# A change to a kernel

A Trainium2 kernel in Tile. Each change is traced through the code before it is run; then its result is given, and at the end why.

## The inputs

From the reference program:

~~~python
D_MODEL = 1024
BATCH = 1
SEQ = 1024
DEPTH = 1
GRID_W = 64
CTX_LEN = 256
HG_HEADS = 4
HG_DK = 128
HG_DV = 128
HG_KEY = HG_HEADS * HG_DK
HG_VAL = HG_HEADS * HG_DV
HG_CHUNK = 64
ATT_HEADS = 8
ATT_KV_HEADS = 2
ATT_HEAD_DIM = 64
ATT_GROUPS = ATT_HEADS // ATT_KV_HEADS
ATT_Q = ATT_HEADS * ATT_HEAD_DIM
ATT_KV = ATT_KV_HEADS * ATT_HEAD_DIM
Q_BLOCK = 128
ROPE_AXIS_DIM = ATT_HEAD_DIM // 2
ROPE_THETA = 10000.0
N_EXPERTS = 16
EC_CAPACITY_FACTOR = 2
EXPERT_FF = 1024
IN_SPLITS = (HG_KEY, HG_KEY, HG_KEY, HG_VAL, HG_VAL, ATT_Q, ATT_KV, ATT_KV, D_MODEL, D_MODEL)
IN_COLS = 3 * HG_KEY + 2 * HG_VAL + ATT_Q + 2 * ATT_KV + 2 * D_MODEL
N_MOD = 6
NORM_EPS = 1e-6
kernel_name = "hybrid_hgrn2_gqa_ec_moe_diffusion_layer"
_drawn_inputs = setup_inputs
def setup_inputs(seed: int = 0) -> dict:
    key = jax.random.key(seed)
    ks = jax.random.split(key, 24)
    n = jax.random.normal
    f32 = jnp.float32
    d = D_MODEL
    return {
        "x": n(ks[0], (BATCH, SEQ, d), f32),
        "c": n(ks[1], (BATCH, d), f32),
        "ctx": n(ks[2], (BATCH, CTX_LEN, d), f32),
        "c_ctx": n(ks[3], (d,), f32),
        "w_mod": n(ks[4], (DEPTH, d, N_MOD * d), f32) * (0.5 * d ** -0.5),
        "b_mod": n(ks[5], (DEPTH, N_MOD * d), f32) * 0.02,
        "norm1_g": 1.0 + 0.1 * n(ks[6], (DEPTH, d), f32),
        "norm2_g": 1.0 + 0.1 * n(ks[7], (DEPTH, d), f32),
        "w_in": n(ks[8], (DEPTH, d, IN_COLS), f32) * d ** -0.5,
        "hg_lb_logits": 0.5 * n(ks[9], (2, DEPTH + 1, HG_KEY), f32),
        "hg_norm_g": 1.0 + 0.1 * n(ks[10], (DEPTH, HG_VAL), f32),
        "q_norm_g": 1.0 + 0.1 * n(ks[11], (DEPTH, ATT_HEAD_DIM), f32),
        "k_norm_g": 1.0 + 0.1 * n(ks[12], (DEPTH, ATT_HEAD_DIM), f32),
        "w_branch_a": n(ks[13], (DEPTH, HG_VAL, d), f32) * HG_VAL ** -0.5,
        "w_branch_b": n(ks[14], (DEPTH, ATT_Q, d), f32) * ATT_Q ** -0.5,
        "w_out": n(ks[15], (DEPTH, d, d), f32) * d ** -0.5,
        "w_router": n(ks[16], (DEPTH, d, N_EXPERTS), f32) * d ** -0.5,
        "w_exp_gate": n(ks[17], (DEPTH, N_EXPERTS, d, EXPERT_FF), f32) * d ** -0.5,
        "w_exp_up": n(ks[18], (DEPTH, N_EXPERTS, d, EXPERT_FF), f32) * d ** -0.5,
        "w_exp_down": n(ks[19], (DEPTH, N_EXPERTS, EXPERT_FF, d), f32) * EXPERT_FF ** -0.5,
        "final_norm_g": 1.0 + 0.1 * n(ks[20], (d,), f32),
    }
def setup_inputs(seed=0):
    import zlib
    import numpy as np
    out = dict(_drawn_inputs(seed))
    spreads = {}
    factors = {'ctx': 8.0,
     'c_ctx': 5.05,
     'b_mod': 4.09,
     'norm2_g': 3.033,
     'hg_norm_g': 4.665,
     'q_norm_g': 8.0,
     'k_norm_g': 8.0}
    for name, (base, spread) in spreads.items():
        noise = np.random.default_rng([zlib.crc32(name.encode()), seed]).standard_normal(out[name].shape)
        drawn = base * np.exp(spread * noise) if base else spread * noise
        out[name] = __import__('jax').numpy.asarray(drawn.astype(out[name].dtype))
    for name, factor in factors.items():
        out[name] = (out[name] * factor).astype(out[name].dtype)
    return out
~~~

## The kernel

This version passes the check below. Parts that the changes do not touch are left out, as marked.

~~~python
from contextlib import ExitStack
import numpy as np
from collections import deque
import concourse.bass as bass
import concourse.tile as tile
from concourse import mybir
F32 = mybir.dt.float32
F32R = mybir.dt.float32r
BF = mybir.dt.bfloat16
I32 = mybir.dt.int32
U8 = mybir.dt.uint8
U16 = mybir.dt.uint16
AF = mybir.ActivationFunctionType
OP = mybir.AluOpType
AX = mybir.AxisListType
PSUM = bass.MemoryType.PSUM
DRAM = bass.MemoryType.DRAM
D = 1024
T = 1024
CT = 256
TT = T + CT
EPS = 1e-6
def view(t, off, dims):
    a = t if isinstance(t, bass.AP) else t[:]
    return bass.AP(tensor=a.tensor, offset=a.offset + off, ap=[list(a.ap[0])] + [list(d) for d in dims])
def dram(a, off, dims):
    return bass.AP(tensor=a.tensor, offset=a.offset + off, ap=[list(d) for d in dims])
def layer(tc, A, out):
    nc = tc.nc
    with ExitStack() as top:
        top.enter_context(tc.manual_schedule(engines={mybir.EngineType.PE}))
        _layer(tc, nc, top, A, out)
def _layer(tc, nc, top, A, out):
# ... lines 34 to 48 left out
    def staged(emit_to, n, dst, p, eng=None):
        x = stg.tile([128, 512], F32, name="stg", tag="stg")
        with tc.high_priority(offset=SH[0]):
# ... lines 52 to 54 left out
    nc.sync.dma_start(ident, A["c_ident"])
# ... lines 56 to 68 left out
    def split(hi, lo, src, eng=None):
        nc.scalar.copy(hi, src)
        (eng or nc.vector).tensor_tensor(lo, src, hi.bitcast(F32), op=OP.subtract)
    CM = 0.4
    class Fill:
# ... lines 74 to 76 left out
        def add(self, name, gen):
            self.q.append((name, gen))
        def step(self):
            name, gen = self.q[0]
            c = next(gen, None)
            if c is None:
                self.q.pop(0)
# ... lines 84 to 101 left out
    class Stream:
        def __init__(self):
            self.specs, self.got, self.n = [], [], 0
        def load(self, n):
            while len(self.got) <= min(n, len(self.specs) - 1):
                self.got.append([wload(*a) for a in self.specs[len(self.got)]])
# ... lines 108 to 115 left out
    def wload(src, kt, ncols, rowlen, off, hl=None):
        raw = wp.tile([128, 2048], F32, name="raw", tag="raw", bufs=1)
        if not hl:
            hl = [wp.tile([128, 2048], F32R, name="w" + x, tag="w%s%d" % (x, nw[0] % 2)) for x in ("hi", "lo")]
            nw[0] += 1
        hi, lo = hl
        f = lambda t: t.rearrange("p (k c) -> p k c", k=kt)
        nc.sync.dma_start(f(raw), dram(src, off, [[rowlen, 128], [128 * rowlen, kt], [1, ncols]]))
        split(f(hi), f(lo), f(raw))
        return f(hi), f(lo)
    def mm3(*a, **kw):
        for _ in mm3g(*a, **kw):
            pass
    def mm3g(p, a, b, nk, first=True, last=True):
        for k in range(nk):
            s, e = first and k == 0, last and k == nk - 1
# ... lines 132 to 137 left out
    ws.specs = [[(A["w_in"], 8, 256, W_IN, c)] for c in order]
    ws.specs += [[(A[n], 4, 512, 1024, c * 512)] for n in ("w_branch_a", "w_branch_b") for c in range(2)]
    ws.specs += [[(A["w_out"], 8, 256, 1024, c * 256)] for c in range(2)]
    hxp = top.enter_context(ExitStack())
    hx_pool = hxp.enter_context(mkpool(name="hx", bufs=1))
    HX = [[hx_pool.tile([128, 8, 512], F32R, name="hx", tag=f"hx0{i}") for i in range(2)]]
# ... lines 144 to 155 left out
    def natural(hi, lo, emit, tiles):
        n = hi.shape[2]
        for t in tiles:
# ... lines 159 to 161 left out
            yield from mm3g(p[:, :n], (lambda k: h[0][:, k, o:o + 128], lambda k: h[1][:, k, o:o + 128]),
                            (lambda k: hi[:, k], lambda k: lo[:, k]), 8)
            emit(t, p[:, :n])
            fill.flushed()
    def transposed(hi, lo, m, emit, ctx, halves=(0, 1)):
        c = slice(m * 128, (m + 1) * 128)
        for h, n, g in ([(HC, CT, 0)] if ctx else []) + [(HX[i], 512, CT + 512 * i) for i in halves]:
            p = pjt()
            yield from mm3g(p[:, :n], (lambda k: hi[:, k, c], lambda k: lo[:, k, c]),
# ... lines 171 to 173 left out
    def dense(gen):
        for _ in gen:
# ... lines 176 to 185 left out
    with ExitStack() as st:
        pool = st.enter_context(mkpool("right", name="pre", bufs=1))
        ps = st.enter_context(mkpool(name="preps", bufs=1, space=PSUM))
        cc = pool.tile([16, 128], F32, name="cc")
        nc.sync.dma_start(cc[:8], A["c"].rearrange("a (k p) -> (a k) p", p=128))
        nc.sync.dma_start(cc[8:], A["c_ctx"].rearrange("(k p) -> k p", p=128))
        X = {}
        def xload(t):
            X[t] = pool.tile([128, D], F32, name="xt", tag="xt", bufs=4)
            nc.sync.dma_start(X[t], A["ctx"][0, t * 128:(t + 1) * 128] if t < 2 else A["x"][0, (t - 2) * 128:(t - 1) * 128])
# ... lines 196 to 198 left out
        for k in range(8):
            w = wp.tile([128, 2048], F32, name="wm", tag=("whi0", "wlo0", "whi1", "wlo1")[k % 4])
            nc.sync.dma_start(w, dram(A["w_mod"], k * 128 * 6144, [[6144, 128], [1, 2048]]))
            wm.append(w)
# ... lines 203 to 206 left out
        nc.scalar.dma_start(n1, A["norm1_g"].rearrange("a (k p) -> (a k) p", p=128))
        bm = pool.tile([16, 128], F32, name="bm")
        nc.scalar.dma_start(bm, A["b_mod"][0, :2048].rearrange("(k p) -> k p", p=128))
        mf = pool.tile([128, 7, 128], F32, name="mf", tag="xnc")
        nc.gpsimd.dma_start(mf, A["c_masks"])
# ... lines 212 to 215 left out
        pt = ps.tile([128, 512], F32, name="ptm", tag="tp", bufs=2)
# ... lines 217 to 226 left out
        def normalise(t):
            ss = pool.tile([128, 1], F32, name="ss", bufs=3)
            scr = pool.tile([128, D], F32, name="scr", tag="scr", bufs=2)
            nc.scalar.activation(scr, X[t], AF.Square, accum_out=ss)
            r = rsqrt(pool, ss, 1, 1.0 / D, "rx")
# ... lines 232 to 236 left out
        def transpose_in(t, dst, o):
            for g in range(2):
                pt = ps.tile([128, 512], F32, name="ptx", tag="tp", bufs=2)
# ... lines 240 to 242 left out
        pm = [ps.tile([4, 512], F32, name=f"pm{j}") for j in range(4)]
# ... lines 244 to 262 left out
        HX.append([hx_pool.tile([128, 8, 512], F32R, name="hx", tag=f"hx1{i}") for i in range(2)])
# ... lines 264 to 270 left out
        pc = ps.tile([128, 512], F32, name="ptc", tag="tp", bufs=2)
# ... lines 272 to 305 left out
    def gain_rows(rows, n):
        nc.scalar.dma_start(rows[:, 0], dram(A[n], 0, [[0, 128], [1, 64]]))
        for a in range(2):
            for f in range(2):
                nc.scalar.dma_start(rows[:, 1, a * 32 + f * 16:a * 32 + f * 16 + 16],
                                    dram(A[n], a * 32 + 16 - f * 16, [[0, 128], [1, 16]]))
# ... lines 312 to 314 left out
    with ExitStack() as st:
# ... lines 316 to 318 left out
        nc.scalar.dma_start(lg, A["hg_lb_logits"].rearrange("a l (h p) -> (a l h) p", p=128))
# ... lines 320 to 338 left out
        for i, n in enumerate(("c_cos", "c_sin")):
            a = pool.tile([128, 8, 64], F32, name="rot", bufs=1, tag="rot%d" % i)
            nc.scalar.dma_start(a, A[n].rearrange("(t p) c -> p t c", p=128))
            (nc.gpsimd, nc.vector)[i].tensor_tensor(a, a, rows[:, i:i + 1].to_broadcast([128, 8, 64]), op=OP.mult)
            rot.append(a)
# ... lines 344 to 350 left out
        with tc.high_priority(offset=LK):
# ... lines 352 to 367 left out
        def keys_turn():
            for g in range(2):
                for t0 in range(0, 10, 4):
                    n = min(4, 10 - t0)
                    kd = [pool.tile([128, 4, 2, 64], F32R, name="kd", tag="kd%d" % i)[:, :n] for i in range(2)]
                    with tc.high_priority(offset=LK):
# ... lines 374 to 393 left out
        for hp in range(2):
            for d in range(2):
                (w,), ahead = ws.next()
                ahead()
                for m in range(2):
                    dense(transposed(*w, m, to_fk(hp * 2 + m, d), True))
                    i = 4 * hp + 2 * d + m
                    for _ in range((i >= KQ) + (i > 9 - KQ)):
                        next(kturn, None)
                for k in range(4 * hp + 2 * d, 4 * hp + 2 * d + 2):
                    for j in range(2):
                        wm = pool.tile([128, 2048], F32, name="wm", tag="wm")
                        nc.sync.dma_start(wm, dram(A["w_mod"], k * 128 * 6144 + 2048 + j * 2048, [[6144, 128], [1, 2048]]))
# ... lines 407 to 426 left out
        nc.scalar.dma_start(br, A["b_mod"][0, 2048:].rearrange("(j c) -> j c", c=512))
# ... lines 428 to 440 left out
    with ExitStack() as st:
        pool = st.enter_context(mkpool("right", name="hg", bufs=1))
        ps = st.enter_context(mkpool(name="hgps", bufs=3, space=PSUM))
        hgn = pool.tile([128, 512], F32, name="hgn")
        nc.sync.dma_start(hgn, dram(A["hg_norm_g"], 0, [[0, 128], [1, 512]]))
# ... lines 446 to 481 left out
        def levels(h):
            q = pool.tile([128, T], F32, name="q", tag="q")
            nc.sync.dma_start(q, sQ[h])
            K = kvp.tile([128, 2, TT], F32, name="K", tag="K", bufs=2)
# ... lines 486 to 494 left out
            for g in range(2):
                p = ps.tile([128, 4, 128], F32, name="psc", tag="psc")
                for j in range(4):
                    c = slice((4 * g + j) * 128, (4 * g + j + 1) * 128)
# ... lines 499 to 503 left out
            for l in range(7):
# ... lines 505 to 508 left out
                for g in range(2):
                    p = ps.tile([128, 4, 128], F32, name="psc", tag="psc")
# ... lines 511 to 517 left out
                def up(dst, off, n, t_off):
                    v = view(dst, off, [[2 * b, n], [1, b]])
                    nc.vector.tensor_tensor(v, v, view(tt, t_off, [[2, n], [0, b]]), op=OP.mult)
                up(Z, 0, T // (2 * b), L + x0 + 1)
                up(Z, T + b, T // (2 * b), x0)
                up(K, 0, TT // (2 * b), 1)
                up(K, TT + b, TT // (2 * b), L)
# ... lines 525 to 529 left out
        def states(h, K, Z, acc, tt):
# ... lines 531 to 534 left out
            for i0 in range(0, 9, 4):
                for d, order in ((0, [0, 1] + list(range(2, 9))), (1, [1, 0] + list(range(9, 2, -1)))):
                    parts.append((d, i0, order[i0:i0 + 4]))
            prev = [None, None]
            def turn(d, cs):
                pk = ps.tile([128, 4, 128], F32, name="pkt", tag="psc")
                for i, c in enumerate(cs):
                    nc.tensor.transpose(pk[:, i], K[:, d, c * 128:(c + 1) * 128], ident)
                kt = pool.tile([128, 4, 128], F32, name="kt", tag="kt", bufs=2)
                nc.scalar.copy(kt[:, :len(cs)], pk[:, :len(cs)])
                return kt
            def advance(d, i0, cs, kt):
                pu = ps.tile([128, 4, 128], F32, name="pu", tag="po")
                for i, c in enumerate(cs):
                    nc.tensor.matmul(pu[:, i], kt[:, i], V[:, c], start=True, stop=True)
                for i, c in enumerate(cs):
                    n = i0 + i
                    if n == 0:
                        cur = pool.tile([128, 128], F32, name="s0", tag="s0", bufs=2)
                        nc.scalar.copy(cur, pu[:, i])
                    else:
                        cur = S[:, d, (n - 1) if d == 0 else 8 - n]
                        nc.vector.scalar_tensor_tensor(cur, prev[d], tt[:, d, c:c + 1], pu[:, i], op0=OP.mult, op1=OP.add)
                    prev[d] = cur
            last = None
            for d, i0, cs in parts:
                kt = turn(d, cs)
                fill.run(FT)
                if last:
                    advance(*last)
                last = (d, i0, cs, kt)
            fill.run(FT)
            advance(*last)
            fill.run(FU)
            outs = []
            for g in range(2):
                gs = pool.tile([128, 4, 128], F32, name="gl", tag="gl", bufs=2)
                nc.sync.dma_start(gs, sG[h, g])
                p = ps.tile([128, 4, 128], F32, name="po", tag="po")
                for j in range(4):
                    c = 4 * g + j
                    cs = slice(c * 128, (c + 1) * 128)
                    nc.tensor.matmul(p[:, j], acc[:, c], V[:, 2 + c], start=True, stop=False)
                    nc.tensor.matmul(p[:, j], Z[:, 1, cs], S[:, 0, c], start=False, stop=False)
                    nc.tensor.matmul(p[:, j], Z[:, 0, cs], S[:, 1, c], start=False, stop=True)
# ... lines 580 to 586 left out
                outs.append(gs)
                fill.run(FO)
            for g, gs in enumerate(outs):
                pt = ps.tile([128, 4, 128], F32, name="pot", tag="psc")
# ... lines 591 to 601 left out
    pj.pop()
# ... lines 603 to 611 left out
    with ExitStack() as st:
        ps = st.enter_context(mkpool(name="atps", bufs=1, space=PSUM))
        KT = []
        for g in range(2):
            KT.append(kvp.tile([128, 2, TT], F32R, name="kT", tag="K", bufs=2))
# ... lines 617 to 629 left out
        for i, (n, a) in enumerate((("c_cos", cq), ("c_sin", sq))):
            nc.scalar.dma_start(a, A[n].rearrange("(t p) c -> p t c", p=128))
# ... lines 632 to 653 left out
        def q_turn(t):
            qs = AH.pop(t)
            for g in range(2):
                QT[t, g] = pool.tile([128, 4, 128], F32R, name="qT", tag="qT", bufs=3)
                p = ps.tile([128, 4, 128], F32R, name="ptq", tag="pt", bufs=NPT)
# ... lines 659 to 663 left out
        def softmax(t, g, h):
# ... lines 665 to 670 left out
            for a, (c0, n, _) in enumerate(SEG):
                s = ps.tile([128, 512], F32, name="s", tag="s", bufs=NS)[:, :n]
                for i in range(2):
                    nc.tensor.matmul(s, QT[t, g][:, h], KT[g][:, i, c0:c0 + n], start=(i == 0), stop=(i == 1))
                with tc.high_priority(offset=HP):
                    nc.vector.tensor_reduce(m[:, a:a + 1], s, axis=AX.X, op=OP.max)
                ss.append(s)
            hp = tc.high_priority(offset=HP)
            hp.__enter__()
            nc.vector.tensor_scalar(m[:, 4:7], m[:, :3], nsc, None, op0=OP.mult, op1=OP.min, accum_out=m[:, 7:8])
            for a, (c0, n, bufs) in enumerate(SEG):
# ... lines 682 to 686 left out
        def turn(t, g, j):
            p = ps.tile([128, 4, 128], F32, name="ptp", tag="pt", bufs=NPT)
# ... lines 689 to 693 left out
        def values(t, g, j):
            if j == 0:
                PV[t, g] = ps.tile([128, 4, 128], F32, name="pv", tag="pv")
            hl = HL.pop((t, g, j))
# ... lines 698 to 704 left out
        def back(t, g):
            o = PV.pop((t, g))
            p = ps.tile([128, 4, 128], F32, name="pto", tag="pt", bufs=NPT)
# ... lines 708 to 717 left out
        def out_turn(t, g):
            on = PV.pop((t, g))
            p = ps.tile([128, 4, 128], F32, name="pto", tag="pt", bufs=NPT)
# ... lines 721 to 731 left out
        def branch_in():
            for n in range(2):
                BA.append(hx_pool.tile([128, 2, 4, 512], F32R, name="ba", tag="hx0%d" % n))
                for k in range(4):
                    x = stg.tile([128, 512], F32, name="stg", tag="stg")
                    nc.sync.dma_start(x, sOH[k, :, n * 512:n * 512 + 512])
                    with tc.high_priority(offset=LB):
                        split(BA[n][:, 0, k], BA[n][:, 1, k], x)
                    yield
        def spilled_in():
            t, g = direct[0]
            for k in range(4):
                e = 128 * (t + (k < 2 or g == 1))
                for o in range(0, e, 512):
# ... lines 746 to 748 left out
                    with tc.high_priority(offset=LB):
                        split(BR[0][:, k, o:o + n], BR[1][:, k, o:o + n], x)
                    yield
        def branch_a():
            for c in range(2):
                (w,), ahead = ws.next()
                ahead()
                for n in range(2):
                    for m in range(4):
                        p = pjt()
                        ts = slice(n * 512, n * 512 + 512)
# ... lines 760 to 773 left out
        for n, (t, g) in enumerate(seq):
# ... lines 775 to 777 left out
            for i in range(20 + LAG - 1):
# ... lines 779 to 782 left out
                if "ge70" in fill.done:
                    opened += 1
                    if opened == 1:
                        comes.append(branch_in())
# ... lines 787 to 801 left out
        for x in comes:
            for _ in x:
                pass
        pj.extend([lambda: ps.tile([128, 512], F32, name="pj", tag="s", bufs=NS)] * 2)
# ... lines 806 to 813 left out
    H = spill.tile([T, D], F32, name="H")
    ACC = spill.tile([T, D], F32, name="ACC")
    epx = top.enter_context(ExitStack())
    mpx = []
    with ExitStack() as st:
        mpx.append(epx.enter_context(mkpool("right", name="mp", bufs=1)))
        mp = mpx[0]
        epa = epx.enter_context(mkpool("right", name="epa", bufs=1))
        ps = st.enter_context(mkpool(name="mgps", bufs=2, space=PSUM))
        comb = consts.tile([128, 2, 128], F32, name="comb", tag="masks")
        wr = comb[:, 0].rearrange("p (k e) -> p k e", e=16)
        nc.sync.dma_start(wr, A["w_router"][0].rearrange("(k p) e -> p k e", p=128))
        hd = comb[:24, 1]
        nc.sync.dma_start(hd[:8], dram(A["norm2_g"], 0, [[128, 8], [1, 128]]))
        nc.sync.dma_start(hd[8:], dram(sMod, 1024, [[128, 16], [1, 128]]))
        cols = rt.tile([128, 24], F32, name="cols")
        c0 = rt.tile([128, 16], F32, name="c0")
        def head():
            pv = ps.tile([128, 512], F32, name="pvc", tag="pth")
            nc.tensor.transpose(pv[:, :24], hd, ident[:24, :24])
            nc.vector.tensor_copy(cols, pv[:, :24])
            nc.vector.scalar_tensor_tensor(cols[:, 16:], cols[:, 16:], 1.0, cols[:, :8], op0=OP.add, op1=OP.mult)
        def head2():
            pc = ps.tile([128, 512], F32, name="pc0", tag="pth")
            for k in range(8):
                nc.tensor.matmul(pc[:, :16], cols[:, 8 + k:9 + k].to_broadcast([128, 128]), wr[:, k], start=(k == 0), stop=(k == 7))
            nc.vector.tensor_copy(c0, pc[:, :16])
# ... lines 841 to 843 left out
        WO[2] = [epa.tile([128, 2048], F32R, name="wo2", tag="eraw%d" % i) for i in range(2)]
        with ExitStack() as st2:
# ... lines 846 to 848 left out
            def gates(c, m, n):
                SG[c, m, n] = []
                for b in range(2):
# ... lines 852 to 854 left out
                    SG[c, m, n].append(sgm)
# ... lines 856 to 861 left out
            for i, (c, m, n) in enumerate(steps):
# ... lines 863 to 871 left out
                if i == 4:
                    WO[2] = wload(A["w_out"], 8, 256, 1024, 512, WO[2])
                ts = slice(n * 512, n * 512 + 512)
                mo = slice(m * 128, m * 128 + 128)
                o = SG.pop((c, m, n))
                p = ps.tile([128, 512], F32, name="pb", tag="pb%d" % (i % 2))
                mm3(p, (lambda k: w[0][:, k, mo], lambda k: w[1][:, k, mo]),
# ... lines 879 to 888 left out
        nc.scalar.dma_start(offs, A["c_offs"])
        iota = epc.tile([128, 129], F32, name="iota")
        nc.scalar.dma_start(iota, A["c_iota"])
        pcol = epc.tile([128, 1], F32, name="pcol")
        nc.scalar.dma_start(pcol, A["c_iota"][0:1, :128].rearrange("a p -> p a"))
# ... lines 894 to 906 left out
        (WO[1],), _ = ws.next()
        WO[3] = wload(A["w_out"], 8, 256, 1024, 768, [pool.tile([128, 2048], F32R, name="wo3%d" % i) for i in range(2)])
        row = {}
        for i, n in enumerate(("g1", "sh2", "s2")):
            row[n] = pool.tile([128, D], F32, name=n)
            nc.sync.dma_start(row[n], sMod[:, i * 1024:(i + 1) * 1024].to_broadcast([128, 1024]))
        n2 = pool.tile([128, D], F32, name="n2", tag="xin", bufs=2)
        nc.sync.dma_start(n2, dram(A["norm2_g"], 0, [[0, 128], [1, D]]))
        nc.vector.scalar_tensor_tensor(row["s2"], row["s2"], 1.0, n2, op0=OP.add, op1=OP.mult)
        mats = pool.tile([128, 2, 128], F32, name="mats", tag="h", bufs=1)
        nc.scalar.dma_start(mats, A["c_mats"])
# ... lines 918 to 920 left out
        def y_mm(t, c, k0=0, k1=8):
            ts = slice(t % 4 * 128, t % 4 * 128 + 128)
            if (t, c) not in PY:
                if c % 2 == 0 or (t, c) == (7, 3):
                    p = ps.tile([128, 512], F32, name="py", tag="pb%d" % (c == 2 or (c == 1)))
                    PY[t, c], PY[t, c + 1] = p[:, :256], p[:, 256:]
                    PY[t, c // 2 * 2, "both"] = p
            mm3(PY[t, c],
                (lambda k: MG[0][(k0 + k) // 4][t // 4][:, (k0 + k) % 4, ts], lambda k: MG[1][(k0 + k) // 4][t // 4][:, (k0 + k) % 4, ts]),
                (lambda k: WO[c][0][:, k0 + k], lambda k: WO[c][1][:, k0 + k]), k1 - k0, first=(k0 == 0), last=(k1 == 8))
        X1 = {}
        def y_part(t, c, nc_):
            ts, cs = slice(t * 128, (t + 1) * 128), slice(c * 256, (c + nc_) * 256)
            if c == 0:
                x = pool.tile([128, D], F32, name="xin", tag="xin", bufs=2)
                nc.sync.dma_start(x, A["x"][0, ts])
                x1 = pool.tile([128, D], F32, name="x1", tag="x1", bufs=3)
                ss = pool.tile([128, 4], F32, name="ss2", bufs=2)
                hT = pool.tile([128, 8, 128], F32, name="hT", tag="hT", bufs=1)
                X1[t] = [x, x1, ss, hT]
            x, x1, ss, _ = X1[t]
            p = PY[t, c, "both"] if nc_ == 2 else PY[t, c]
            nc.vector.tensor_tensor(x1[:, cs], p, row["g1"][:, cs], op=OP.mult)
            nc.vector.tensor_tensor(x1[:, cs], x1[:, cs], x[:, cs], op=OP.add)
            nc.scalar.activation(x[:, cs], x1[:, cs], AF.Square, scale=1.0 / 32, accum_out=ss[:, c:c + 1])
            if c + nc_ == 4:
# ... lines 947 to 953 left out
                X1[t].append(r)
                h = pool.tile([128, D], F32, name="h", tag="h", bufs=1)
# ... lines 956 to 958 left out
        def x1_turn(t, c, nc_):
            _, x1, _, hT, *_ = X1[t]
            p = ps.tile([128, 4, 128], F32, name="pth", tag="pth")[:, :2 * nc_]
            for k in range(2 * nc_):
                nc.tensor.transpose(p[:, k], x1[:, (2 * c + k) * 128:(2 * c + k + 1) * 128], ident)
            (nc.vector.tensor_copy if c == 2 else nc.scalar.copy)(hT[:, 2 * c:2 * c + 2 * nc_], p)
        def router(t):
            _, _, _, hT, r = X1.pop(t)
            p = ps.tile([128, 512], F32, name="plg", tag="pth")[:, :16]
            for k in range(8):
                nc.tensor.matmul(p, hT[:, k], wr[:, k], start=(k == 0), stop=(k == 7))
            m = pool.tile([128, 4], F32, name="rm", tag="rm", bufs=2)
            e = pool.tile([128, 16], F32, name="re", tag="re", bufs=2)
            with tc.high_priority(offset=100):
                nc.vector.scalar_tensor_tensor(e, p, r, c0, op0=OP.mult, op1=OP.add)
                nc.vector.tensor_reduce(m[:, 0:1], e, axis=AX.X, op=OP.max)
                nc.vector.tensor_scalar(m[:, 1:2], m[:, 0:1], -1.0, None, op0=OP.mult)
                nc.scalar.activation(e, e, AF.Exp, bias=m[:, 1:2], scale=1.0, accum_out=m[:, 2:3])
                nc.vector.reciprocal(m[:, 3:4], m[:, 2:3])
                nc.vector.tensor_scalar(aff[:, t], e, m[:, 3:4], None, op0=OP.mult)
        def spread(t):
            ab = pool.tile([128, 16, 8], F32, name="affb", tag="affb")
            with tc.high_priority(offset=100):
                nc.scalar.copy(ab, aff[:, t, :, None].to_broadcast([128, 16, 8]))
                p = ps.tile([128, 512], F32, name="psp", tag="pth")[:, :128]
                nc.tensor.transpose(p, ab.rearrange("p e r -> p (e r)"), ident)
                nc.vector.tensor_copy(ar16[:, t * 128:(t + 1) * 128], p.bitcast(U16)[:, 1::2])
                nc.scalar.copy(ar[:, t * 128:(t + 1) * 128], p)
        for k in ((0, 6), (6, 8)):
            for t in range(2):
                for c in (0, 2):
                    y_mm(t, c, *k)
        NN, QT_ = 1, 7
        TN = (0, 0, 1, 1, 1, 2, 2, 2)
        turns = deque()
        def after(t, c):
            if c % 2 and t < QT_:
                y_part(t, c - 1, 2)
                turns.append(lambda: x1_turn(t, c - 1, 2))
            elif t == QT_:
                if c == 1:
                    y_part(t, 0, 2)
                    turns.append(lambda: x1_turn(t, 0, 2))
                if c > 1:
                    y_part(t, c, 1)
                    turns.append(lambda: x1_turn(t, c, 1))
            if c == 3:
                turns.append(lambda: router(t))
                turns.extend([lambda: None] * NN + [lambda: spread(t)])
        for c in (1, 3):
            for t in range(2):
                y_mm(t, c)
                after(t, c)
        for t in range(2, 8):
            for c in range(4):
                y_mm(t, c)
                for _ in range(TN[t]):
                    if turns:
                        turns.popleft()()
                after(t, c)
        while turns:
            turns.popleft()()
# ... lines 1021 to 1027 stand in the diff
    epb = epx.enter_context(mkpool("right", name="epb", bufs=1))
    mgs = [[(mpx[0], "mg%d%d%d" % (i, c, n)) for c in range(2) for i in range(2)] for n in range(2)]
    slots = [(epe, "early%d" % i) for i in range(EE)] + [(wp, "raw")] + mgs[0]
    slots += [(epa, "eraw%d" % i) for i in range(2)] + mgs[1] + [(wp, "w%s%d" % (x, i)) for i in range(2) for x in ("hi", "lo")]
    slots += [(epb, "eraw%d" % i) for i in range(RB)]
    CAP = 128
    pos = rt.tile([128, 16, 8], BF, name="pos")
    aux = rt.tile([128, 8, 16, 5], BF, name="aux")
    with ExitStack() as st:
        pool = st.enter_context(mkpool(name="tk", bufs=1))
        ps = st.enter_context(mkpool(name="tkps", bufs=1, space=PSUM))
        w3 = pool.tile([128, 8, 16], F32, name="w3")
        nc.gpsimd.tensor_copy(aux[:, :, :, 0], iota[:, :8, None].to_broadcast([128, 8, 16]))
        nc.gpsimd.tensor_copy(aux[:, :, :, 1], pcol[:, :, None].to_broadcast([128, 8, 16]))
        nc.gpsimd.tensor_copy(aux[:, :, :, 2], aff)
        nc.gpsimd.tensor_tensor(w3, aff, aux[:, :, :, 2], op=OP.subtract)
        nc.gpsimd.tensor_copy(aux[:, :, :, 3], w3)
        nc.gpsimd.tensor_tensor(aux[:, :, :, 4], w3, aux[:, :, :, 3], op=OP.subtract)
        base = None
        cand = of16[:, 0:1]
        for i in range(10):
            sh = 27 - 3 * i
            junk = pool.tile([128, T], BF, name="junk", tag="junk")
            cnt = pool.tile([128, 1], F32, name="cnt", tag="cnt", bufs=2)
            if i < 4:
                nc.vector.tensor_scalar(junk, ar16, cand, None, op0=OP.is_ge, op1=OP.add, accum_out=cnt)
            else:
                nc.vector.tensor_scalar(junk, ar, cand.bitcast(F32), None, op0=OP.is_ge, op1=OP.add, accum_out=cnt)
            fl = pool.tile([128, 1], BF, name="fl", tag="fl", bufs=2)
            nc.vector.tensor_scalar(fl, cnt, float(CAP) - 0.5, None, op0=OP.is_gt)
            pn = ps.tile([128, 1], F32, name="pn", tag="pn", bufs=2)
            nc.tensor.matmul(pn, blk, fl, start=True, stop=True)
            if i < 7:
                unit = float(1 << sh) / (65536.0 if i < 4 else 1.0)
                if base is None:
                    bo = of16[:, 1:2]
                else:
                    bo = pool.tile([128, 1], F32, name="bo", tag="bo", bufs=2)
                    if i == 3:
                        nc.vector.scalar_tensor_tensor(bo, base, 65536.0, offs[:, 4:5], op0=OP.mult, op1=OP.add)
                        unit = float(1 << sh)
                    else:
                        nc.vector.tensor_tensor(bo, base, (of16 if i < 3 else offs)[:, i + 1:i + 2], op=OP.add)
                cand = pool.tile([128, 1], F32 if i < 3 else I32, name="cand", tag="candf" if i < 3 else "cand", bufs=2)
                nc.vector.scalar_tensor_tensor(cand, pn, unit, bo, op0=OP.mult, op1=OP.add)
                b2 = pool.tile([128, 1], F32, name="base2", tag="basef", bufs=2)
# ... lines 1074 to 1096 left out
        pt = ps.tile([128, 128], F32, name="ptr")
        nc.tensor.transpose(pt, base.bitcast(F32).to_broadcast([128, 128]), ident)
        thr = pool.tile([128, 16], F32, name="thr")
        nc.vector.tensor_copy(thr, view(pt, 0, [[8, 16]]))
        tb = thr[:, None, :].to_broadcast([128, 8, 16])
        ge = pool.tile([128, 8, 2, 16], BF, name="ge")
        nc.vector.tensor_tensor(ge[:, :, 0], aff, tb, op=OP.is_gt)
        nc.vector.tensor_tensor(ge[:, :, 1], aff, tb, op=OP.is_equal)
        gt8 = pool.tile([128, 16], BF, name="gt8")
        with nc.allow_low_precision("counts up to 8"):
            nc.vector.tensor_reduce(gt8, ge[:, :, 0].rearrange("p t e -> p e t"), axis=AX.X, op=OP.add)
        pp2 = ps.tile([128, 8, 2, 16], F32, name="pp2")
        nc.tensor.matmul(pp2.rearrange("p a b c -> p (a b c)"), tri, ge.rearrange("p a b c -> p (a b c)"), start=True, stop=False)
        for j in range(7):
            nc.tensor.matmul(pp2[:, j + 1:].rearrange("p a b c -> p a (b c)"), onesb,
                             ge[:, j:j + 1].rearrange("p a b c -> p a (b c)").to_broadcast([128, 7 - j, 32]),
                             start=False, stop=False)
        nc.tensor.matmul(pp2[:, :, 1], onesb, gt8[:, None, :].to_broadcast([128, 8, 16]), start=False, stop=True)
        w = pool.tile([128, 8, 2, 16], F32, name="w")
        nc.vector.tensor_tensor(w, pp2, ge, op=OP.mult)
        nc.vector.tensor_tensor(pos.rearrange("p e t -> p t e"), w[:, :, 0], w[:, :, 1], op=OP.add)
    with ExitStack() as st:
        ep = st.enter_context(mkpool(name="ep", bufs=1))
        ps = st.enter_context(mkpool(name="eps", bufs=2, space=PSUM))
        g2 = epc.tile([128, D], F32, name="g2", tag="ar")
        GI, ohs = {}, [None]
        spare = [slots.pop()]
        eh = st.enter_context(mkpool(name="eh", bufs=1))
        def route(e):
            oh = epc.tile([128, 128, 8], BF, name="oh", tag="ar16")
            nc.vector.tensor_tensor(oh, iob, pos[:, e:e + 1].to_broadcast([128, 128, 8]), op=OP.is_equal)
            ohs[0] = oh
            p = ps.tile([128, 4, 128], F32, name="px", tag="pt")
            for t in range(8):
                nc.tensor.matmul(p[:, 0, :5], oh[:, :, t], aux[:, t, e], start=(t == 0), stop=(t == 7))
            idx = ep.tile([128, 1], I32, name="idx", tag="idx", bufs=3)
            ax = ep.tile([128, 8], F32, name="ax", tag="ax", bufs=3)
            nc.vector.tensor_scalar(idx, p[:, 0, 0:1], 128.0, p[:, 0, 1:2], op0=OP.mult, op1=OP.add)
            nc.vector.tensor_copy(ax[:, :5], p[:, 0, :5])
            nc.vector.scalar_tensor_tensor(ax[:, 6:7], ax[:, 0:1], 128.0, ax[:, 1:2], op0=OP.mult, op1=OP.add)
            gt = ep.tile([128, 1], F32, name="gt", tag="gt", bufs=3)
            nc.vector.tensor_tensor(ax[:, 5:6], ax[:, 2:3], ax[:, 3:4], op=OP.add)
            nc.vector.tensor_tensor(gt, ax[:, 5:6], ax[:, 4:5], op=OP.add)
            xe = ep.tile([128, D], F32, name="xe", tag="xe", bufs=1)
            nc.gpsimd.indirect_dma_start(out=xe, out_offset=None, in_=H,
                                         in_offset=bass.IndirectOffsetOnAxis(ap=idx[:, :1], axis=0))
            GI[e] = (idx, gt, xe, ax)
# ... lines 1144 to 1186 stand in the diff
            for i in range(WM):
                nc.tensor.matmul(pw, ohs[0][:, :, i % 8], iob.rearrange("p a b -> p (a b)")[:, :512], start=True, stop=True)
# ... lines 1189 to 1223 stand in the diff
                    with tc.high_priority(offset=HE):
                        nc.vector.scalar_tensor_tensor(ye[:, cs], py[n], gt, g2[:, cs], op0=OP.mult, op1=OP.mult)
# ... lines 1226 to 1237 stand in the diff
            nc.sync.dma_start(fg, dram(A["final_norm_g"], 0, [[0, 128], [1, D]]))
            for t in range(0, 8, 2):
                q, tag = slots.pop(0)
                x2 = q.tile([128, 2, D], F32, name="x2", tag=tag)
# ... lines 1242 to 1248 stand in the diff
                hl = [h[:, n] for h in ylp]
                with tc.high_priority(offset=HE):
                    nc.vector.scalar_tensor_tensor(y, py[n], gt, g2[:, cs], op0=OP.mult, op1=OP.mult)
                    split(hl[0], hl[1], y)
                YL[n] = hl
            def last_add(t, n):
                cs = slice(n * 512, n * 512 + 512)
                p = ps.tile([128, 512], F32, name="pl", tag="pgu%d" % (t % 2))
                for i in range(2):
                    nc.tensor.matmul(p, oh[:, t], YL[n][i], start=(i == 0), stop=(i == 1))
                if n == 0:
                    SS[t] = ep.tile([128, 4], F32, name="fss", bufs=8)
                with tc.high_priority(offset=HE if n == 0 else 0):
                    nc.vector.tensor_tensor(X2[t][:, cs], X2[t][:, cs], p, op=OP.add)
                    sq = epc.tile([128, 512], F32, name="fsq", tag="ar16")
# ... lines 1264 to 1274 stand in the diff
                    for u in range(max(LA[3], t + LA[4]), min(8, t + LA[4] + 1)) if t else range(LA[3], min(8, LA[4] + 1)):
                        last_add(u, 0)
                    last_add(t, 1)
                    ss = SS[t]
                    with tc.high_priority(offset=HE):
                        nc.gpsimd.tensor_scalar(ss[:, 2:3], ss[:, :1], ss[:, 1:2], EPS, op0=OP.add, op1=OP.add)
                        nc.gpsimd.tensor_tensor(ss[:, 3:4], ss[:, 2:3], mhalf[:, :1], op=OP.pow)
                if t >= LT:
                    u = t - LT
                    if u in PF:
                        nc.scalar.activation(X2[u][:, :512], X2[u][:, :512], AF.Copy, scale=SS[u][:, 3:4])
                        nc.vector.scalar_tensor_tensor(X2[u][:, 512:], X2[u][:, 512:], SS[u][:, 3:4], fg[:, 512:], op0=OP.mult, op1=OP.mult)
                    else:
                        nc.vector.scalar_tensor_tensor(X2[u], X2[u], SS[u][:, 3:4], fg, op0=OP.mult, op1=OP.mult)
                    nc.sync.dma_start(out[0, u * 128:(u + 1) * 128], X2[u])
    epx.close()
def consts_np():
    t = np.arange(128)
    masks = np.zeros((128, 7, 128), np.float32)
    for l in range(7):
        h = 1 << l
        masks[:, l] = (t[:, None] // (2 * h) == t[None] // (2 * h)) & (t[:, None] // h != t[None] // h)
    inv = 10000.0 ** (-np.arange(0, 32, 2, dtype=np.float32) / np.float32(32))
    tk = np.arange(T)
    ang = np.stack([(tk // 64)[:, None] * inv, (tk % 64)[:, None] * inv], 1).astype(np.float32)
    cos = np.repeat(np.cos(ang)[:, :, None], 2, 2).reshape(T, 64).astype(np.float32)
    sin = np.stack([-np.sin(ang), np.sin(ang)], 2).reshape(T, 64).astype(np.float32)
    mats = np.stack([t[:, None] <= t[None], t[:, None] // 8 == t[None] // 8], 1).astype(np.float32)
    r = np.arange(128) % 8
    offs = np.stack([np.where(r < 7, (r + 1) << (27 - 3 * i), 1 << 30) for i in range(10)], 1).astype(np.int32)
    iota = np.tile(np.arange(129, dtype=np.float32), (128, 1))
    return {"c_mats": mats, "c_offs": offs, "c_iota": iota, "c_cos": cos, "c_sin": sin, "c_ident": np.eye(128, dtype=np.float32), "c_masks": masks}
_INS = ["x", "c", "ctx", "c_ctx", "w_mod", "b_mod", "norm1_g", "norm2_g", "w_in", "hg_lb_logits", "hg_norm_g",
        "q_norm_g", "k_norm_g", "w_branch_a", "w_branch_b", "w_out", "w_router", "w_exp_gate", "w_exp_up",
        "w_exp_down", "final_norm_g"]
def kernel(**inputs):
    import concourse.bacc as bacc
    from concourse.bass_utils import run_bass_kernel_spmd
    nc = bacc.Bacc("TRN2", target_bir_lowering=False, num_devices=1)
    arrays, A = {}, {}
    host = {n: np.ascontiguousarray(inputs[n]) for n in _INS}
    host.update(consts_np())
    for n, a in host.items():
        arrays["in_" + n] = a
        A[n] = nc.dram_tensor("in_" + n, a.shape, mybir.dt.from_np(a.dtype), kind="ExternalInput").ap()
    out = nc.dram_tensor("out_0", (1, T, D), F32, kind="ExternalOutput").ap()
    with tile.TileContext(nc) as tc:
        layer(tc, A, out)
    r = run_bass_kernel_spmd(nc, [arrays], core_ids=[0])
    return r.results[0]["out_0"]
~~~

## The check

Each version is built for the chip and then run in the instruction-level simulator with its race detector on. The run must end, and the outputs must be finite and agree with the reference within bounds. A version can fail by a data race, a semaphore race, a deadlock, NaN or inf, wrong values, a read of memory that it has not written, or a refusal by the build. The simulator fills memory that was never written with NaN and refuses most reads of bytes that still belong to an earlier tile. Tile gives a tile its slot at its first write; tiles of one tag take their slots in the order in which the code first writes them, while other ready work may be reordered; a deadlock over slots is found when the kernel is built.

## Change 1, to the kernel above

~~~diff
--- before.py
+++ after.py
@@ -1021,7 +1021,7 @@
     wpx.close()
     EE, RB, RH = 2, 1, 3
     HE, SP, WM = 200, 2, 11
-    HK = (3, 9, 12)
+    HK = (4, 8, 3, 7, 11)
     LA = (2, 4, 4, 4, 1)
     LT, PF = 2, range(7)
     nchunk, was = [0], []
@@ -1144,43 +1144,65 @@
         XT = {}
         def enter(e, g):
             if g == 0:
-                XT[e] = [ep.tile([128, 8, 128], F32R, name="xeT", tag="xeT%d" % i) for i in range(2)]
+                XT[e] = [ep.tile([128, 8, 128], F32R, name="xeT", tag="xeT%d" % i, bufs=2) for i in range(2)]
             hl, xe = XT[e], GI[e][2]
             p = ps.tile([128, 4, 128], F32, name="pxt", tag="pt")
             for k in range(4):
                 nc.tensor.transpose(p[:, k].bitcast(F32R), xe[:, (4 * g + k) * 128:(4 * g + k + 1) * 128].bitcast(F32R), identr)
             with tc.high_priority(offset=HE):
                 split(hl[0][:, 4 * g:4 * g + 4], hl[1][:, 4 * g:4 * g + 4], p)
-        def chunk(src, e, n, kh):
-            i = nchunk[0]
+        def chunk(src, e, r0, nr, c0, ncol):
             nchunk[0] += 1
             if was:
                 slots.append(was.pop())
             (q, tag), (q2, tag2) = slots.pop(0), spare[0]
             spare[0] = (q, tag)
             was.append((q2, tag2))
-            raw = q.tile([128, 4, 512], F32, name="eraw", tag=tag)
-            nc.sync.dma_start(raw, dram(src, e * D * 1024 + kh * 512 * 1024 + n * 512, [[1024, 128], [128 * 1024, 4], [1, 512]]))
-            lo = q2.tile([128, 4, 512], F32R, name="elo", tag=tag2)
-            hi = epb.tile([128, 4, 512], F32R, name="ehi", tag="ehi", bufs=RH)
-            for i in range(0, 4, 4 // SP):
-                j = slice(i, i + 4 // SP)
+            raw = q.tile([128, nr, ncol], F32, name="eraw", tag=tag)
+            nc.sync.dma_start(raw, dram(src, e * D * 1024 + r0 * 128 * 1024 + c0, [[1024, 128], [128 * 1024, nr], [1, ncol]]))
+            lo = q2.tile([128, nr, ncol], F32R, name="elo", tag=tag2)
+            hi = epb.tile([128, nr, ncol], F32R, name="ehi", tag="ehi", bufs=RH)
+            for i in range(0, nr, nr // SP):
+                j = slice(i, i + nr // SP)
                 split(hi[:, j], lo[:, j], raw[:, j], nc.gpsimd if nchunk[0] <= RH else None)
             return hi, lo
+        def wide(p, x, nm, e, hooks={}):
+            for q in range(4):
+                w = chunk(A[nm], e, 2 * q, 2, 0, 1024)
+                for i in range(2):
+                    k = 2 * q + i
+                    for n in range(2):
+                        cs = slice(512 * n, 512 * n + 512)
+                        mm3(p[n], (lambda _: x[0][:, k], lambda _: x[1][:, k]), (lambda _: w[0][:, i, cs], lambda _: w[1][:, i, cs]),
+                            1, first=(k == 0), last=(k == 7))
+                        if 2 * k + n in hooks:
+                            hooks[2 * k + n]()
         def mmx(p, x, w, kh, hooks={}):
             for k, _ in enumerate(mm3g(p, (lambda k: x[0][:, 4 * kh + k], lambda k: x[1][:, 4 * kh + k]),
                                        (lambda k: w[0][:, k], lambda k: w[1][:, k]), 4, first=(kh == 0), last=(kh == 1))):
                 if k in hooks:
                     hooks[k]()
-        def hid_turn(hT, hd, n):
+        HT, HD = {}, {}
+        def hid_turn(e, n):
             if n == 0:
                 h = ep.tile([128, 2, 8, 128], F32R, name="hdT", tag="hdT")
-                hT[:] = [h[:, 0], h[:, 1]]
+                HT[e] = [h[:, 0], h[:, 1]]
+            hT, hd = HT[e], HD[e][n]
             p = ps.tile([128, 4, 128], F32, name="pht", tag="pt")
             for k in range(4):
                 nc.tensor.transpose(p[:, k], hd[:, k * 128:(k + 1) * 128], ident)
             with tc.high_priority(offset=HE):
                 split(hT[0][:, 4 * n:4 * n + 4], hT[1][:, 4 * n:4 * n + 4], p)
+        def gated(e, hooks={}):
+            pg = [ps.tile([128, 512], F32, name="pg", tag="pgu0") for n in range(2)]
+            wide(pg, XT[e], "w_exp_gate", e, hooks)
+            HD[e] = [eh.tile([128, 512], F32, name="hd", tag="hd", bufs=2) for n in range(2)]
+            with tc.high_priority(offset=HE):
+                for n in range(2):
+                    nc.scalar.activation(HD[e][n], pg[n], AF.Silu)
+        def up(e, p, n):
+            with tc.high_priority(offset=HE):
+                nc.vector.tensor_tensor(HD[e][n], HD[e][n], p, op=OP.mult)
         with tc.high_priority(offset=1000):
             route(0)
             pw = ps.tile([128, 512], F32, name="pw", tag="py")
@@ -1189,35 +1211,20 @@
             enter(0, 0)
             enter(0, 1)
         nc.scalar.dma_start(g2, sMod[:, 3072:].to_broadcast([128, 1024]))
+        gated(0, {1: lambda: route(1)})
         for e in range(16):
-            idx, gt, _, ax = GI.pop(e)
-            x = XT.pop(e)
-            hT, hds = [], []
-            for n in range(2):
-                pgu = []
-                for i, nm in enumerate(("w_exp_gate", "w_exp_up")):
-                    p = ps.tile([128, 512], F32, name="pgu", tag="pgu%d" % i)
-                    for kh in range(2):
-                        mmx(p, x, chunk(A[nm], e, n, kh), kh)
-                        if n == 1 and i == 0 and kh == 0:
-                            hid_turn(hT, hds[0], 0)
-                        if n == 0 and i == 0 and kh == 0 and e < 15:
-                            route(e + 1)
-                    pgu.append(p)
-                hd = eh.tile([128, 512], F32, name="hd", tag="hd")
-                with tc.high_priority(offset=HE):
-                    nc.scalar.activation(hd, pgu[0], AF.Silu)
-                    nc.vector.tensor_tensor(hd, hd, pgu[1], op=OP.mult)
-                hds.append(hd)
-            py = [ps.tile([128, 512], F32, name="pye", tag="py") for n in range(2)]
-            hooks = {HK[0]: lambda: hid_turn(hT, hds[1], 1)}
+            pu = [ps.tile([128, 512], F32, name="pu", tag="pgu1") for n in range(2)]
             if e < 15:
-                hooks.update({HK[1 + g]: lambda g=g: enter(e + 1, g) for g in range(2)})
-            if e < 15:
-                for kh in range(2):
-                    for n in range(2):
-                        o = 4 * (2 * kh + n)
-                        mmx(py[n], hT, chunk(A["w_exp_down"], e, n, kh), kh, {k - o: f for k, f in hooks.items()})
+                wide(pu, XT[e], "w_exp_up", e, {HK[g]: lambda g=g: enter(e + 1, g) for g in range(2)})
+                for n in range(2):
+                    up(e, pu[n], n)
+                hooks = {HK[2 + n]: lambda n=n: hid_turn(e, n) for n in range(2)}
+                if e < 14:
+                    hooks[HK[4]] = lambda: route(e + 2)
+                gated(e + 1, hooks)
+                idx, gt, _, ax = GI.pop(e)
+                py = [ps.tile([128, 512], F32, name="pye", tag="py") for n in range(2)]
+                wide(py, HT[e], "w_exp_down", e)
                 ye = eh.tile([128, D], F32, name="ye", tag="ye")
                 for n in range(2):
                     cs = slice(n * 512, n * 512 + 512)
@@ -1226,12 +1233,20 @@
                 nc.gpsimd.indirect_dma_start(out=ACC, out_offset=bass.IndirectOffsetOnAxis(ap=idx[:, :1], axis=0),
                                              in_=ye, in_offset=None, compute_op=OP.add)
                 continue
+            idx, gt, _, ax = GI.pop(e)
+            x = XT[e]
+            for n in range(2):
+                for kh in range(2):
+                    mmx(pu[n], x, chunk(A["w_exp_up"], e, 4 * kh, 4, 512 * n, 512), kh,
+                        {3: lambda: hid_turn(e, 0)} if (n, kh) == (1, 0) else {})
+                up(e, pu[n], n)
+            py = [ps.tile([128, 512], F32, name="pye", tag="py") for n in range(2)]
             tm = ep.tile([128, 8], F32, name="tm")
             nc.vector.tensor_scalar(tm, iota[:, :8], -128.0, ax[:, 6:7], op0=OP.mult, op1=OP.add)
             oh = ep.tile([128, 8, 128], F32R, name="ohl", tag="xe")
             nc.vector.tensor_tensor(oh, iota[:, None, :128].to_broadcast([128, 8, 128]),
                                     tm[:, :, None].to_broadcast([128, 8, 128]), op=OP.is_equal)
-            wd = [[chunk(A["w_exp_down"], e, n, kh) for kh in range(2)] for n in range(2)]
+            wd = [[chunk(A["w_exp_down"], e, 4 * kh, 4, 512 * n, 512) for kh in range(2)] for n in range(2)]
             X2, SS = {}, {}
             q, tag = slots.pop(0)
             fg = q.tile([128, 2, D], F32, name="fg", tag=tag)[:, 0]
@@ -1242,7 +1257,7 @@
                 nc.sync.dma_start(x2, ACC[t * 128:t * 128 + 256].rearrange("(a p) c -> p a c", p=128))
                 X2[t], X2[t + 1] = x2[:, 0], x2[:, 1]
             YL = {}
-            ylp = [ep.tile([128, 2, 512], F32R, name="ylp", tag="xeT%d" % i) for i in range(2)]
+            ylp = [ep.tile([128, 2, 512], F32R, name="ylp", tag="xeT%d" % i, bufs=2) for i in range(2)]
             def last_ye(n):
                 cs = slice(n * 512, n * 512 + 512)
                 y = eh.tile([128, 512], F32, name="yl", tag="ye")
@@ -1264,11 +1279,11 @@
                     nc.scalar.activation(sq, X2[t][:, cs], AF.Square, scale=1.0 / 32, accum_out=SS[t][:, n:n + 1])
                 if n == 0 and t in PF:
                     nc.gpsimd.tensor_tensor(X2[t][:, cs], X2[t][:, cs], fg[:, cs], op=OP.mult)
-            mmx(py[0], hT, wd[0][0], 0, {1: lambda: hid_turn(hT, hds[1], 1)})
-            mmx(py[0], hT, wd[0][1], 1)
+            mmx(py[0], HT[e], wd[0][0], 0, {1: lambda: hid_turn(e, 1)})
+            mmx(py[0], HT[e], wd[0][1], 1)
             last_ye(0)
-            mmx(py[1], hT, wd[1][0], 0, {3: lambda: [last_add(t, 0) for t in range(LA[0])]})
-            mmx(py[1], hT, wd[1][1], 1, {k: (lambda k=k: [last_add(t, 0) for t in range(LA[k], LA[k + 1])]) for k in range(3)})
+            mmx(py[1], HT[e], wd[1][0], 0, {3: lambda: [last_add(t, 0) for t in range(LA[0])]})
+            mmx(py[1], HT[e], wd[1][1], 1, {k: (lambda k=k: [last_add(t, 0) for t in range(LA[k], LA[k + 1])]) for k in range(3)})
             last_ye(1)
             for t in range(8 + LT):
                 if t < 8:
~~~

### Trace

1. The diff, hunk by hunk.
   - Constants: `HK` grows from 3 entries to 5. `EE, RB, RH = 2, 1, 3` stay.
   - `enter`: the tags `xeT0` and `xeT1` get `bufs=2`.
   - `chunk`: the slice is now `r0, nr, c0, ncol`, and the three tiles become `[128, nr, ncol]`.
   - New helpers: `wide` fills two PSUM tiles from four chunks. `hid_turn` goes through the dicts `HT` and `HD`. `gated` takes `pgu0` twice and `hd` with `bufs=2`. `up` multiplies into `HD`.
   - Expert loop: the gate of expert e+1 runs between up and down of e. `pu` takes `pgu1` twice.
   - Last expert: `mmx` with 4 x 512 chunks, and `ylp` on `xeT%d` with `bufs=2`.

2. Chunk indices. Are the right weights read?
   - `wide` calls `chunk(A[nm], e, 2 * q, 2, 0, 1024)`. q=0 covers rows 0–255, q=2 covers 512–767 and q=3 covers 768–1023.
   - The pattern `[[1024, 128], [128 * 1024, nr], [1, ncol]]` puts row block 2q+i at index i, and `k = 2 * q + i` matches it with `x[0][:, k]`.
   - In the split loop, nr=2 with SP=2 steps by 1 and nr=4 steps by 2. Each covers the tile.
   - For e=15, `4 * kh, 4, 512 * n, 512` gives the earlier offsets. The indices close.

3. PSUM. The pool `eps` has `bufs=2` and tags `pt`, `pgu0`, `pgu1` and `py`, so 8 banks of 2 KiB, which is full but not over.
   - Could the interleaved groups p[0] and p[1] clear each other's bits? The Trainium skill's PSUM page says `first_mm` clears one 2 KiB bank over the quadrants written. Each p[n] is a whole bank, so `first=(k == 0)` on one leaves the other alone.
   - `pg` of e+1 reuses `pgu0` after the Silu of e. `pu` of e+1 reuses `pgu1` after `up(e, pu[n], n)`. Closed.

4. Order of XT and xe.
   - Before the loop: `route(0)`, both halves of `enter(0, ...)`, then `gated(0, {1: lambda: route(1)})`.
   - e=0: up(0) runs `enter(1, 0)` at 4 and `enter(1, 1)` at 8. gated(1) then runs `hid_turn(0, 0)` at 3, `hid_turn(0, 1)` at 7 and `route(2)` at 11.
   - The single `xe` slot is rewritten by route(2) after both halves of enter(1) read it.
   - e=13: gated(14) runs `route(15)`. e=14: up(14) enters 15, gated(15) has no route, and down(14) follows.
   - XT[e+2] takes the XT[e] slot, whose last reader up(e) precedes it. No cycle.

5. HD, HT and the three-slot tags.
   - `HD[e + 1]` is written after gate(e+1), whose hooks 3 and 7 already read both HD[e] tiles. Two slots suffice.
   - HT[e+1] is first written in gated(e+2), after down(e) on PE.
   - At `route(e + 2)` the live `idx` and `gt` belong to e, e+1 and e+2: three slots, with e-1's scatter issued earlier.
   - `hid_turn(15, 0)` follows `up(15, pu[0], 0)`. `hid_turn(15, 1)` is emitted before the kh=1 matmuls that read blocks 4–7. Closed.

6. Slot rotation. Each expert still takes 4 + 4 + 4 chunks, 192 in all, so `fg` and `x2` find the same slots as before. A raw tile of 2 x 1024 fp32 is 8192 bytes, as 4 x 512 was. Closed.

7. Space. `bufs=2` on `xeT0` and `xeT1` adds 2 x 4096 bytes, and a second `hd` adds 2048: 10 240 bytes per partition, with `EE`, `RB` and `RH` unchanged. Does it fit? These tiles are all held while the expert loop runs:
   - Slots: `early` 2, `raw` 1, `mgs[0]` 4, `eraw` in epa 2, `mgs[1]` 4, `w` 4, `eraw` in epb 1. That is 18 x 8192 = 147 456. All are used, since 192 chunks cycle through them; the one popped into `spare` joins the rotation.
   - `ehi`: 3 x 8192 = 24 576. Running total 172 032.
   - `xeT0` and `xeT1`: 2 x 2 x 4096 = 16 384. Total 188 416.
   - `hdT`, `[128, 2, 8, 128]`: 8192. Total 196 608.
   - `xe`: 4096. Total 200 704.
   - `hd`: 2 x 2048 = 4096. Total 204 800.
   - `ye`: 4096. Total 208 896.
   - `g2` on tag `ar`: 4096. Total 212 992.

8. The limit. The Trainium skill's SBUF page gives 224 KiB active per partition and about 208 KiB usable after the 16 KiB DMA-descriptor scratch, which is 212 992 bytes.
   - The list above already equals that, with several live tiles not yet counted.
   - `oh` on `ar16` is 128 x 8 x 2 = 2048. `iob`, read as a flat `p (a b)` operand of at least the same extent, is 2048 if it is stored in full.
   - `iota` is 516, `ident` 512, `comb` 1024, `pos` 256 and `aux` 1280.
   - The sum is about 220 676 bytes, some 7.5 KiB above the limit, before `identr` and the small tiles.

9. Is this count consistent with the passing version? Without the 10 240 new bytes the same list gives about 210 436, under 212 992 by some 2.5 KiB. So the old layout fitted closely, and the growth is about four times the visible remainder.

10. Could pools share bytes and rescue it? `wpx.close()` stands in the context before the change, but `(wp, "raw")` and the `w` tags are still slots after it, so their bytes must be reserved. `ep` and `eh` are open in the same `ExitStack` as the loop, and `epb`, `epa` and `mpx[0]` live until `epx.close()`. All of these stay open throughout the loop, so none can overlay another. Where `epe` and `epc` are opened is left out, but tiles of both are used in the loop.

11. Weighing. Orders, banks, indices and slot lifetimes close in steps 2 to 6. The one fault is space: `tag="xeT%d" % i, bufs=2` and `tag="hd", bufs=2` add 10 KiB to a partition with about 2.5 KiB left, and no other buffer shrinks. It is met when the pools are placed, before any instruction runs. The forecast is that the build refuses the kernel for lack of SBUF space; the remaining doubt lies in the pool declarations left out.

Verdict before the run: the build refuses it (chance of passing: 13 in 100).

### Result

The version was refused by the build.

~~~text
ValueError: Not enough space for pool "ep" with 28.5625 kb per partition, max_allocated=0 in MemoryType.SB. There was 26.5625 kb per partition left
  Pool allocated at kernel.py:1119
  line 1337, in kernel: layer(tc, A, out)
  line 30, in layer: with ExitStack() as top:
~~~

## Trying a fix

Step 7 found this fault. The 28.5625 kb are `xeT0`/`xeT1` 16, `hdT` 8, `xe` 4 and small tiles 0.5625. Only 26.5625 were left, and `eh` needs 8 more, so 10 must go: 16 come from `epb`, by dropping its single `eraw` and one of three `ehi` buffers.

~~~diff
--- before.py
+++ after.py
@@ -1020,5 +1020,5 @@
             turns.popleft()()
     wpx.close()
-    EE, RB, RH = 2, 1, 3
+    EE, RB, RH = 2, 0, 2
     HE, SP, WM = 200, 2, 11
     HK = (4, 8, 3, 7, 11)
~~~

With 26.5625 + 16 = 42.5625 kb left, `ep` and `eh` take 36.5625 and 6 remain. The first `elo` now waits for `wlo1`, whose readers stand earlier. The hoisted `wd` chunks wait for an `ehi` slot from the third on instead of the fourth; no reader of the first needs a later chunk. The rotation keeps 17 slots. The main risk is a slot deadlock there or a fault that the refusal hid. Chance of passing: 84 in 100.

The patched version passed the check.

The run confirms that both pools are placed and that no slot deadlock or second fault follows; it was not made on a chip. The patch cures the fault. It gives up the one `eraw` slot of `epb` and a third `ehi` buffer, and keeps the new order. Either cut alone frees 8 of the 10, and was not run. `RH` also sets `nchunk[0] <= RH`, so the third chunk's subtraction leaves `nc.gpsimd`, which the try left unsaid.

## Why change 1 failed

The rule that decides the case comes from the message: a pool has to fit in what is left of each partition when it is placed. The Trainium skill's SBUF page gives the size behind it, about 208 KiB usable of 224. Before the change, one buffer for each of `xeT0`, `xeT1` and `hd` protected these lines: `ep` and `eh` together filled the room exactly, so any growth had to be paid for by a cut elsewhere.

On a chip. The build refuses this version, so no program exists and nothing reaches a chip.

The trace in hindsight. Step 7 decided it: 10 240 added bytes with no buffer shrunk. The result settles the doubt about the unseen pool declarations. Step 7's "212 992" does equal 208 KiB, but it and step 8's "about 220 676" rest on which tiles are resident; `iob` and the pool `epe` of the `early` slots are declared on left-out lines, and `comb` takes the tag `masks`, whose slot has the size of its largest tile. Step 9's "under 212 992 by some 2.5 KiB", which step 11 repeats as "about 2.5 KiB left", is false as a measure of the room: the message puts `ep` 2 KiB over with 8 KiB of growth in it, so the old `ep` left 6 KiB, and the old `eh` (`hd` 2048, `ye` 4096) took all of it.

To carry over. **To carry over.** When a change adds `bufs` to tags in a nearly full SBUF, add up the new bytes per partition for each pool and compare them with the room left; what does not fit must be freed elsewhere, for instance by shrinking another buffer, such as a prefetch slot count.
